# A change to a kernel

A Trainium2 kernel in raw Bass. Each change is traced through the code before it is run; then its result is given, and at the end why.

## The inputs

From the reference program:

~~~python
D_MODEL = 1024
BATCH = 1
SEQ = 256
DEPTH = 2
GRID_W = 64
CTX_LEN = 256
A_HEADS = 8
A_KV_HEADS = 2
A_HEAD_DIM = 64
ROPE_THETA = 10000.0
Q_BLOCK = 128
B_HEADS = 4
B_HEAD_DIM = 128
B_CHUNK = 128
B_CONV = 3
POOL_WINDOWS = (2, 4, 8, 16)
POOL_GROUP = D_MODEL // 4
N_EXPERTS = 16
EC_FACTOR = 2
D_EXPERT = 1024
NORM_EPS = 1e-6
A_Q = A_HEADS * A_HEAD_DIM
A_KV = A_KV_HEADS * A_HEAD_DIM
B_W = B_HEADS * B_HEAD_DIM
N_GATES = 2 * 2 * B_HEADS
EVEN_IN = A_Q + 2 * A_KV + 4 * B_W + N_GATES
MIX_W = A_Q + B_W
EVEN_SPLITS = (A_Q, A_Q + A_KV, A_Q + 2 * A_KV, A_Q + 2 * A_KV + B_W, A_Q + 2 * A_KV + 2 * B_W,
               A_Q + 2 * A_KV + 3 * B_W, A_Q + 2 * A_KV + 4 * B_W)
N_EVEN = (DEPTH + 1) // 2
N_ODD = DEPTH // 2
CHUNK = 64
D_FF = 2816
A_HEADS_2 = 4
A_QK_DIM = 64
A_V_DIM = 2 * A_QK_DIM
A_WIDTH = A_HEADS_2 * A_V_DIM
A_COLS = 3 * A_WIDTH
B_HEAD_DIM_2 = 64
B_WIDTH = D_MODEL - A_WIDTH
B_HEADS_2 = B_WIDTH // B_HEAD_DIM_2
B_DECAY_RANK = 64
B_A_RANK = 64
def setup_inputs(seed=0):
    out = dict(first_inputs(seed))
    for name, value in second_inputs(seed + 1).items():
        if name != "x":
            out[name + "_2"] = value
    return out
def setup_inputs(seed=0):
    import zlib
    import numpy as np
    out = dict(_drawn_inputs(seed))
    spreads = {}
    factors = {'g_norm1': 3.933,
     'g_qnorm': 8.0,
     'g_knorm': 8.0,
     'g_hnorm': 5.078,
     'rwkv_w_up_2': 8.0,
     'g_norm2': 4.744}
    for name, (base, spread) in spreads.items():
        noise = np.random.default_rng([zlib.crc32(name.encode()), seed]).standard_normal(out[name].shape)
        drawn = base * np.exp(spread * noise) if base else spread * noise
        out[name] = __import__('jax').numpy.asarray(drawn.astype(out[name].dtype))
    for name, factor in factors.items():
        out[name] = (out[name] * factor).astype(out[name].dtype)
    return out
~~~

## The kernel

This version passes the check below. Parts that the changes do not touch are left out, as marked.

~~~python
from contextlib import ExitStack
import numpy as np
import concourse.bass as bass
from concourse import mybir
F32 = mybir.dt.float32
F32R = mybir.dt.float32r
U32 = mybir.dt.uint32
ALU = mybir.AluOpType
ACT = mybir.ActivationFunctionType
AX = mybir.AxisListType.X
D = 1024
T = 256
EPS = 1e-6
SLOT = 4096
NEG = 1e30
# ... lines 16 to 20 left out
    at, n = {}, 0
    for name, k in (("cc", 16), ("g1", 16), ("g2", 16), ("bm", 96), ("nrm", 48), ("conv", 24), ("bgate", 1),
                    ("mu", 14), ("vec", 28)):
        at[name] = n
        n += k
    return at, n
def shape_constants():
# ... lines 28 to 43 left out
    rows = (np.arange(256) // 64).astype(f)
# ... lines 45 to 74 left out
    bias = np.where(allowed[None], -slopes[:, None, None] * np.abs(t[:, None] - t[None, :])[None], -NEG).astype(f)
# ... lines 76 to 93 left out
class Events:
    def __init__(self, nc, ctx):
        self.nc, self.ctx = nc, ctx
        self.sems, self.count, self.total, self.value = {}, {}, {}, {}
# ... lines 98 to 101 left out
    def up(self, name, *key, by=1):
        self.count[name] = self.count.get(name, 0) + by
        if key:
            assert not self.total or self.value[(name, *key)] == (name, self.count[name]), (name, key)
            self.value[(name, *key)] = (name, self.count[name])
        return self.sem(name), by
    def alias(self, name, *key):
        self.value[key] = (name, self.count[name])
    def at(self, *key):
        name, n = self.value.get(key, (None, 0))
        assert name or not self.total, key
        return (self.sem(name), n) if name else None
    def last(self, name):
        n = self.count.get(name, 0)
        return (self.sem(name), n) if n else None
    def end(self, *names):
        return [(self.sem(n), self.total[n]) for n in names if n in self.total]
# ... lines 119 to 123 left out
    def wait_ge(self, *events):
        need = {}
        for sem, n in (x for x in events if x is not None):
            if n > self.seen.get(sem.num, 0):
                need[sem.num] = (sem, max(n, need.get(sem.num, (sem, 0))[1]))
        for num, (sem, n) in need.items():
            self.e.wait_ge(sem, n)
            self.seen[num] = n
# ... lines 132 to 136 left out
class Psum:
    def __init__(self, ps):
        self.ps, self.bank = ps, {}
# ... lines 140 to 142 left out
    def take(self, ids, key, *freed):
        n = self.turn.get(ids, 0)
        self.turn[ids] = n + 1
        b = ids[n % len(ids)]
        self.bank[key] = b
        before = self.freed.get(b, ())
        self.freed[b] = freed
        return self.ps[:, b, :], before
    def of(self, *key):
        return self.ps[:, self.bank.get(key, 0), :]
class Ring:
    def __init__(self, tiles, E):
        self.tiles, self.E = tiles, E
# ... lines 156 to 158 left out
        self.turn, self.before = {}, {}
    def take(self, ids, name):
        n = self.turn.get(ids, 0)
        self.turn[ids] = n + 1
        i = ids[n % len(ids)]
        self.slot[name] = i
        before = self.before.get(i)
        self.before[i] = name
        return self.tiles[i], before, f"slot{i}"
    def of(self, name):
        return self.tiles[self.slot.get(name, 0)]
# ... lines 170 to 174 left out
    def at(self, name, at, shape, dt=F32):
        self.names[name] = self.names.get(name, 0) + 1
        if self.names[name] > 1:
            name = f"{name}{self.names[name]}"
        n = int(np.prod(shape))
        a = self.nc.alloc_sbuf_tensor_at(name, [128, n], dt, offset=self.base + 4 * at)[:, :]
        axes = "abcdef"[:len(shape)]
        if len(shape) > 1:
            a = a.rearrange(f"p ({' '.join(axes)}) -> p {' '.join(axes)}", **dict(zip(axes[:-1], shape[:-1])))
        return a
    def take(self, name, *shape, dt=F32):
        self.top = -(-self.top // 8) * 8
        a = self.at(name, self.top, shape, dt)
        self.top += int(np.prod(shape))
        assert self.top <= self.n, (name, self.top, self.n)
        return a
def mm(e, out, pairs, start=True, stop=True):
    n = len(pairs)
    for i, (l, r) in enumerate(pairs):
        ins = e.matmul(out, l, r, start=start and i == 0, stop=stop and i == n - 1, skip_group_check=True)
    return ins
# ... lines 196 to 212 left out
def every8(a, k):
    return a.rearrange("p (q k) -> p k q", k=8)[:, k, :]
def halves(a):
    return [a[:, 0, :], a[:, 1, :]]
def heads4(a):
    return a.rearrange("p (h d) -> p h d", h=4)
class Shared:
    def __init__(self, nc, ctx, I, out):
        self.nc, self.I, self.out = nc, I, out
        self.E = Events(nc, ctx)
        base = -(-nc.sbuf_base // 32) * 32
        ctx.enter_context(nc.sbuf_tensor("slab", [128, 53200 + 8], F32))
# ... lines 225 to 228 left out
        self.M = Memory(nc, base + 4 * 6 * SLOT, 53200 - 6 * SLOT)
        self.extra = self.M.n - 2 * SLOT
        self.R = Ring([ring[:, i, :] for i in range(6)] + [self.M.at(f"ring{i}", self.extra + i * SLOT, (SLOT,)) for i in range(2)], self.E)
        self.ps = ctx.enter_context(nc.psum_tensor("ps", [128, 8, 512], F32))
        self.B = Psum(self.ps)
        M = self.M
        self.X = M.take("X", 2, D)
# ... lines 236 to 238 left out
        M.top = -(-M.top // 8) * 8
        self.base_tile = k
        self.ident, self.iota = k[:, 0:128], k[:, 128:384]
        self.iota_p = [k[:, 384:385], k[:, 385:386]]
        self.eps, self.eps_ln, self.onecol = k[:, 386:387], k[:, 387:388], k[:, 388:389]
        self.bones, self.ones = k[:, 400:528], k[:, 656:784]
        self.keep = M.top
        self.router = [M.take(f"router{i}", 8, 16) for i in range(2)]
        self.gate = M.take("gate", 2, D)
        self.colm = [M.take(f"colm{i}", 48, 2) for i in range(2)]
        self.AC = [M.take(f"AC{i}", 2, 8, 2) for i in range(2)]
        self.at_pr = M.top
        self.PR = M.take("mod_rows", 2, 512)
# ... lines 252 to 257 stand in the diff
    def restart(self):
        self.E.restart()
# ... lines 260 to 268 left out
    def act_rms(self, a, w, sem, key, src, junk, st, n, *ready):
        E = self.E
        w.wait_ge(*ready)
        a.activation(junk, src, ACT.Square, accum_out=st[:, 0:1]).then_inc(*E.up(sem))
        w.wait_ge(E.last(sem))
        a.activation(st[:, 1:2], st[:, 0:1], ACT.Sqrt, scale=1.0 / n, bias=self.eps).then_inc(*E.up(sem, "root", *key))
    def dve_rms(self, v, w, sem, key, root, out, src, st, *ready):
        E = self.E
        w.wait_ge(root)
        v.reciprocal(st[:, 1:2], st[:, 1:2]).then_inc(*E.up(sem))
        w.wait_ge(E.last(sem), *ready)
        v.tensor_scalar(out, src, st[:, 1:2], None, ALU.mult).then_inc(*E.up(sem, "normed", *key))
    def pe_columns(self, e, w, sem, key, rows, nk, ids, evac, *ready, first=0, of=lambda a, k: a[:, k * 128:(k + 1) * 128]):
        E = self.E
        for kc in range(first, nk, 2):
            ps, free = self.B.take(ids, (sem, "col", *key, kc), (evac[kc // 2 % 2], "col", *key, kc))
            w.wait_ge(*(E.at(*f) for f in free), *ready)
            for u in range(2):
                for tt in range(2):
                    ins = e.transpose(ps[:, (2 * u + tt) * 128:(2 * u + tt + 1) * 128],
                                      of(rows[tt], kc + u), self.ident)
            ins.then_inc(*E.up(sem, "col", *key, kc))
    def dve_columns(self, v, w, sem, key, dst, pe, scale=None, shift=None, nk=8, off=0):
        E = self.E
        for kc in range(0, nk, 4):
            ps = self.B.of(pe, "col", *key, kc)
            w.wait_ge(E.at(pe, "col", *key, kc))
            if scale is None:
                v.tensor_copy(dst[:, kc:kc + 2, off:off + 256], ps.rearrange("p (a b) -> p a b", a=2)).then_inc(*E.up(sem, "col", *key, kc))
                continue
            for u in range(2):
                ins = v.tensor_scalar(dst[:, kc + u, off:off + 256], ps[:, u * 256:(u + 1) * 256], scale(kc + u), shift(kc + u),
                                      ALU.mult, ALU.add)
            ins.then_inc(*E.up(sem, "col", *key, kc))
    def act_columns(self, a, w, sem, key, dst, pe, scale=None, shift=None, nk=8, off=0):
        E = self.E
        for kc in range(2, nk, 4):
            ps = self.B.of(pe, "col", *key, kc)
            w.wait_ge(E.at(pe, "col", *key, kc))
            if scale is None:
                a.activation(dst[:, kc:kc + 2, off:off + 256], ps.rearrange("p (a b) -> p a b", a=2), ACT.Copy).then_inc(
                    *E.up(sem, "col", *key, kc))
                continue
            for u in range(2):
                ins = a.activation(dst[:, kc + u, off:off + 256], ps[:, u * 256:(u + 1) * 256], ACT.Identity,
                                   scale=scale(kc + u), bias=shift(kc + u))
            ins.then_inc(*E.up(sem, "col", *key, kc))
    def columns_done(self, dve, act, key, nk=8):
        return [self.E.at((dve, act)[kc // 2 % 2], "col", *key, kc) for kc in range(0, nk, 2)]
    def act_column_parts(self, a, w, sem, key, hi, pe, scale):
        E = self.E
# ... lines 320 to 326 left out
        E = self.E
# ... lines 328 to 336 left out
class Seam:
    Y_BANKS = (4, 6)
    def __init__(self, S):
        self.S = S
        M = S.M
# ... lines 342 to 347 left out
        self.st = M.take("seam_st", 2, 16)
        self.at_h = M.top
# ... lines 350 to 352 left out
        E = self.S.E
# ... lines 354 to 365 left out
        S, E, st = self.S, self.S.E, self.st[:, t, 8 * (what == "pre"):8 * (what == "pre") + 8]
# ... lines 367 to 375 left out
        S, E = self.S, self.S.E
# ... lines 377 to 379 left out
        S = self.S
        self.act_sums(a, w, "pre", n, t, 1.0 / D, S.eps, lambda hf: S.X[:, t, self.half(hf)], lambda hf: [self.S.E.at(*x(t, hf))])
    def act_high(self, a, w, n, t, at):
        S, E, B = self.S, self.S.E, self.S.B
        for k in range(8):
            ps = B.of("seam", n, t, k // 2)
            w.wait_ge(E.at("seam_pe", "col", n, t, k // 2))
            a.activation(self.HH[:, k, 128 * t:128 * t + 128], ps[:, 128 * (k % 2):128 * (k % 2) + 128], ACT.Copy,
                         scale=S.col("nrm", 1, 8 * at + k)).then_inc(*E.up("seam_act", "high", n, t, k))
    def x_of(self, n):
        return lambda t, hf: ("seam_dve", "x", n, t, hf)
# ... lines 391 to 405 left out
        E = self.S.E
# ... lines 407 to 411 left out
        S, E, st = self.S, self.S.E, self.st[:, t, 4:5]
# ... lines 413 to 419 left out
        S, E, st = self.S, self.S.E, self.st[:, t, 12:13]
# ... lines 421 to 425 left out
        S, E, B = self.S, self.S.E, self.S.B
# ... lines 427 to 444 left out
        S = self.S
# ... lines 446 to 451 left out
    def pe(self, e, w, n, t):
        S, E, B = self.S, self.S.E, self.S.B
        for pair in range(4):
            ps, free = B.take((0, 1, 2, 3), ("seam", n, t, pair), ("seam_dve", "low", n, t, 2 * pair + 1))
            w.wait_ge(*(E.at(*f) for f in free), E.at("seam_dve", "diagonal", n, t))
            for q in range(2):
                k = 2 * pair + q
                ins = e.matmul(ps[:, 128 * q:128 * q + 128], S.X[:, t, 128 * k:128 * k + 128], self.DG[:, t, :], start=True, stop=True,
                               skip_group_check=True)
            ins.then_inc(*E.up("seam_pe", "col", n, t, pair))
    def pe_rows(self, e, w, n, t, out, wh, wl):
        E, r = self.S.E, slice(128 * t, 128 * t + 128)
# ... lines 464 to 471 left out
class Parts:
    def __init__(self, S, buffers, loads):
        self.S, self.buffers = S, buffers
        self.names, self.n = [x[0] for x in loads], {x[0]: x[1] for x in loads}
        self.high, self.before, last = {}, {}, {}
        for at, (name, _, allowed) in enumerate(loads):
# ... lines 478 to 481 left out
        for at, name in enumerate(self.names):
# ... lines 483 to 488 left out
        S, n = self.S, self.n[name]
        return S.R.of(name)[:, 0:n], self.buffers[self.high[name]][:, 0:n], S.ring_r[:, S.R.slot.get(name, 0), 0:n]
    def of(self, name, k):
        _, hi, lo = self.views(name)
        return hi.rearrange("p (k n) -> p k n", k=k), lo.rearrange("p (k n) -> p k n", k=k)
    def ready(self, name):
        return self.S.E.at("split_dve", name, 1)
    def act(self, a, w, name):
        E = self.S.E
        s, hi, _ = self.views(name)
        n, before = self.n[name], self.before[name]
# ... lines 500 to 504 left out
        E = self.S.E
# ... lines 506 to 519 left out
def sp_columns(S, sp, w, ids, name, W, c0, n):
    s, before, sem = S.R.take(ids, name)
# ... lines 522 to 525 left out
def sp_neighbours(S, sp, w, ids, name, W, k0):
    s, before, sem = S.R.take(ids, name)
# ... lines 528 to 530 left out
def sp_rows(S, sp, w, ids, name, W, k0, nk):
    s, before, sem = S.R.take(ids, name)
# ... lines 533 to 538 left out
        self.S = S
    def sp(self, sp, w):
        S, E = self.S, self.S.E
# ... lines 542 to 544 left out
        S, E = self.S, self.S.E
# ... lines 546 to 552 left out
    def pool(self, g, w):
        S, E = self.S, self.S.E
        at = S.col_at["g2"]
        for i in range(2):
            for k in range(8):
                c = at + 8 * i + k
                g.dma_start(S.g2[16 * k:16 * k + 16, i, :], S.I["vc"][:, c:c + 1].rearrange("(a b) c -> a (b c)", b=8),
                            allow_slow_non_contiguous=True).then_inc(*E.up("second", by=16))
            g.dma_start(S.b2[:, i, :, :], S.I["b_mod"][i:i + 1, 3072:5120].rearrange("a (w p k) -> (a p) w k", w=2, k=8)).then_inc(*E.up("second", by=16))
    def dve(self, v, w):
        S, E = self.S, self.S.E
        w.wait_ge(*E.end("const"))
        v.memset(S.sc, 0.0).then_inc(*E.up("mod_dve", "zero"))
        v.tensor_reduce(S.pick, S.ident.rearrange("p (j c) -> p c j", j=4)[:, 0:2, :], AX, ALU.add).then_inc(*E.up("mod_dve", "pick"))
class Modulation:
    SECOND = (6, 7, 8, 9)
    def __init__(self, S):
        self.S = S
# ... lines 571 to 574 left out
        S, E = self.S, self.S.E
        i, blk = self.blocks[n]
        ps, free = S.B.take(ids, ("mod", n), ("mod_dve", "column", n))
# ... lines 578 to 586 left out
        S, E = self.S, self.S.E
        blk = self.blocks[n][1]
        ps, row = S.B.of("mod", n), S.PR[:, n % 2, :]
# ... lines 590 to 598 left out
        S, E = self.S, self.S.E
        i, blk = self.blocks[n]
        ps = S.B.of("mod", n)
# ... lines 602 to 611 left out
        E = self.S.E
# ... lines 613 to 617 left out
        S, E = self.S, self.S.E
# ... lines 619 to 623 left out
        S, E = self.S, self.S.E
# ... lines 625 to 629 left out
    def pe_gate(self, e, w, i, which, ids, *ready, by=None):
        S, E = self.S, self.S.E
        for hf in range(2):
            ps, free = S.B.take(ids, ("gate", i, which, hf), by[hf] if by else ((f"mod_act", f"mod_dve")[hf], "gate", i, which))
            w.wait_ge(*(E.at(*f) for f in free), *ready)
            for q in range(4):
                t = 24 * which + 16 + 4 * hf + q
                ins = e.matmul(ps[:, 128 * q:128 * q + 128], S.colm[i][:, t, 0:1].broadcast_to([128, 128]), S.ident, start=True, stop=True,
                               skip_group_check=True)
            ins.then_inc(*E.up("mod_pe", "gate", i, which, hf))
    def act_gate(self, a, w, i, which):
        S, E = self.S, self.S.E
        w.wait_ge(E.at("mod_pe", "gate", i, which, 0))
        a.activation(S.gate[:, which, 0:512], S.B.of("gate", i, which, 0), ACT.Copy).then_inc(*E.up("mod_act", "gate", i, which))
    def dve_gate(self, v, w, i, which):
        S, E = self.S, self.S.E
        w.wait_ge(E.at("mod_pe", "gate", i, which, 1))
        v.tensor_copy(S.gate[:, which, 512:1024], S.B.of("gate", i, which, 1)).then_inc(*E.up("mod_dve", "gate", i, which))
# ... lines 648 to 658 left out
    def pe_rest(self, e, w):
        E = self.S.E
        rest = self.rest()
        for at in range(len(rest) + 1):
# ... lines 663 to 667 left out
                w.wait_ge(E.at("mod_act", "row", n))
                self.pe_sums(e, n)
            yield
# ... lines 671 to 676 stand in the diff
            if at:
                self.dve_column(v, w, rest[at - 1][0])
            yield
        for which in range(2):
            self.dve_gate(v, w, 0, which)
            yield
# ... lines 683 to 689 stand in the diff
        for n, _ in self.rest():
            w.wait_ge(E.at("mod_pe", "product", n), E.at("mod_pe", "turned", n - 2))
            a.activation(S.PR[:, n % 2, :], S.B.of("mod", n), ACT.Copy).then_inc(*E.up("mod_act", "row", n))
# ... lines 693 to 700 left out
class Even:
    SLOTS = (0, 1, 2)
    def __init__(self, S, mod):
        self.S, self.mod = S, mod
        M = S.M
        self.top = M.top
        self.stat = M.take("ev_stat", 96)
# ... lines 708 to 721 left out
        M.top = -(-M.top // 8) * 8
# ... lines 723 to 725 left out
        self.HT = self.QK
        at2 = M.top
        self.XN, self.CTX = M.take("ev_XN", 2, D), M.take("CTX", 2, D)
        self.junk = self.QK[:, 0:4, :].rearrange("p (a b) c -> p a (b c)", a=2)
        M.top = at2
        self.RAW = M.take("RAW", 8, 512)
        M.top = at2
# ... lines 733 to 748 left out
        M.top = self.top
# ... lines 750 to 754 left out
        at = names.index(("in", c0)) + 1
        return names[at] if at < len(names) else None
    def sp(self, sp, w):
        S, E = self.S, self.S.E
# ... lines 759 to 766 left out
    def pe(self, e, w):
        S, E, B = self.S, self.S.E, self.S.B
        six = (0, 1, 2, 3, 4, 5)
        ev = ("even_dve", "even_act")
        normed = {x: [E.at("even_dve", "normed", x, t) for t in range(2)] for x in ("lat", "ctx")}
# ... lines 772 to 780 left out
        ps, free = B.take(six, ("gates",), ("even_dve", "gates"))
# ... lines 782 to 820 left out
        S, E, B = self.S, self.S.E, self.S.B
        for (c0, n), tiles, by, what in self.row_forms():
# ... lines 823 to 833 left out
    def pe_gates(self, e, w):
        S, E, B = self.S, self.S.E, self.S.B
# ... lines 836 to 843 left out
        R = slice(0, 36)
        for n, (src, by) in enumerate(((self.BB, "even_dve"), (self.G16, "even_act"))):
# ... lines 846 to 851 left out
        ps, free = B.take(four, ("ends",), ("even_dve", "ends"))
# ... lines 853 to 863 left out
        S, E, B = self.S, self.S.E, self.S.B
# ... lines 865 to 884 left out
        S, E, B = self.S, self.S.E, self.S.B
# ... lines 886 to 916 left out
    def rows(self):
        return self.MT[:, 4:8, :].rearrange("p (a b) c -> p a (b c)", a=2)
    def turned(self):
        E = self.S.E
# ... lines 921 to 926 left out
        E = self.S.E
        return [E.at("even_dve", "gatecol", 0), E.at("even_act", "gatecol", 1), E.at("even_act", "kr", 2), E.at("even_dve", "kr", 3),
                E.at("even_act", "v", 3), E.at("even_pool", "one"), E.at("even_dve", "ends"), E.at("even_act", "ws"), E.at("even_pe", "o", 3)]
    def pe_lanes(self, e, w):
        S, E, B = self.S, self.S.E, self.S.B
        R = slice(0, 36)
# ... lines 933 to 963 left out
        S, E, B = self.S, self.S.E, self.S.B
        ps, free = B.take((2,), ("hm", h), ("lane_act", "hmt", h))
# ... lines 966 to 970 left out
        S, E, B = self.S, self.S.E, self.S.B
# ... lines 972 to 981 left out
        A, C = S.scale_of(0, 0), S.shift_of(0, 0)
# ... lines 983 to 993 left out
        for first, lo, nxt in ((4, 0, 2), (0, 256, 3)):
# ... lines 995 to 1000 left out
                v.tensor_scalar(d, s, w1, None, ALU.mult).then_inc(*E.up("even_dve"))
                w.wait_ge(E.last("even_dve"))
                v.scalar_tensor_tensor(d[:, :, 1:256], s[:, :, 0:255], w0, d[:, :, 1:256], ALU.mult, ALU.add).then_inc(*E.up("even_dve"))
                w.wait_ge(E.last("even_dve"))
                v.scalar_tensor_tensor(d[:, :, 0:255], s[:, :, 1:256], w2, d[:, :, 0:255], ALU.mult, ALU.add).then_inc(*E.up("even_dve", "conv", j))
# ... lines 1006 to 1016 left out
                v.tensor_tensor(S.X[:, t, sl], S.X[:, t, sl], self.tmp[:, half, :], ALU.add).then_inc(*E.up("even_dve", "x", half, t))
    def dve_rows(self, v, w):
        S, E, B = self.S, self.S.E, self.S.B
        for n, ((c0, cols), tiles, by, what) in enumerate(self.row_forms()):
# ... lines 1021 to 1028 left out
                    v.tensor_copy(self.VA[:, t, :], ps[:, 128:256]).then_inc(*E.up("even_dve", "kv", t))
                yield
    def dve_gates(self, v, w):
        S, E, B = self.S, self.S.E, self.S.B
# ... lines 1033 to 1039 left out
            v.tensor_copy(straight(dst[32:36, :]), flip(ps[32:36, :])).then_inc(*E.up("even_dve", "pick", n))
        yield
        R = slice(0, 36)
        w.wait_ge(E.last("even_dve"))
        v.scalar_tensor_tensor(BB[R, :], LF[R, :], -1.0, LF[R, :], ALU.mult, ALU.max).then_inc(*E.up("even_dve", "absf"))
        w.wait_ge(E.at("even_act", "lnf"))
        v.scalar_tensor_tensor(LF[R, :], LF[R, :], 0.0, BB[R, :], ALU.min, ALU.subtract).then_inc(*E.up("even_dve"))
# ... lines 1047 to 1049 left out
        v.tensor_tensor_scan(BB[R, :], one, LF[R, :], 0.0, ALU.mult, ALU.add).then_inc(*E.up("even_dve"))
        w.wait_ge(E.last("even_dve"))
        v.tensor_tensor(IG[R, :], IG[R, :], BB[R, :], ALU.subtract).then_inc(*E.up("even_dve"))
# ... lines 1053 to 1220 left out
    def act(self, a, w):
# ... lines 1222 to 1227 left out
        A, C = S.scale_of(0, 0), S.shift_of(0, 0)
# ... lines 1229 to 1269 left out
    def act_gates(self, a, w):
        S, E, B = self.S, self.S.E, self.S.B
        R = slice(0, 36)
# ... lines 1273 to 1375 left out
    def pool_loads(self, g):
# ... lines 1377 to 1384 left out
        for i in range(2):
            g.dma_start(S.router[i], S.I["w_router"][i].rearrange("(p k) e -> p k e", k=8)).then_inc(*E.up("routers", by=16))
    def pool(self, g, w):
        S, E = self.S, self.S.E
        for j in range(4, 8):
            w.wait_ge(E.at("even_act", "qk", j))
            g.tensor_scalar(self.QK[:, j, :], self.QK[:, j, :], 128.0 ** -0.5, None, ALU.mult).then_inc(*E.up("even_pool", "k", j))
        g.memset(self.V1[:, :, :, 128:129], 1.0).then_inc(*E.up("even_pool", "one"))
        w.wait_ge(E.at("even_dve", "conv", 3))
        g.memset(self.IG, 0.0)
        g.memset(self.LF, 0.0).then_inc(*E.up("even_pool", "zero"))
        rope = self.rope[:, 0, :, :].unsqueeze(2)
        w.wait_ge(E.at("att_dve", "normed", 0))
        g.tensor_tensor(self.T1[:, 0:256].rearrange("p (t h d) -> p t h d", t=2, h=2), self.KA[:, 2:4, :, 0, :], rope.broadcast_to([128, 2, 2, 64]),
                        ALU.mult).then_inc(*E.up("att_pool", "cos", 0))
        w.wait_ge(E.at("att_dve", "normed", 1))
        g.tensor_tensor(self.T1.rearrange("p (t h d) -> p t h d", t=2, h=8), self.QA.rearrange("p t (h d) -> p t h d", h=8),
                        rope.broadcast_to([128, 2, 8, 64]), ALU.mult).then_inc(*E.up("att_pool", "cos", 1))
MOE = ("moe_pe", "moe_dve", "moe_act", "moe_pool")
class Moe:
    SLOTS = (0, 3, 4, 5, 1, 2, 6, 7)
    def __init__(self, S, mod):
# ... lines 1407 to 1409 left out
        self.XS = M.take("XS", 8, 512)
        at_x = M.top
        self.XN = M.take("moe_XN", 2, D)
# ... lines 1413 to 1429 stand in the diff
        self.GU = [ps[:, 0, 0:256], ps[:, 1, 0:256]]
        self.O = [ps[:, 2, :], ps[:, 3, :]]
# ... lines 1432 to 1435 left out
    def halves_of(self, n):
        for which, name in enumerate(("w_exp_gate", "w_exp_up")):
            for hk in range(2):
                yield which, name, hk
    def sp(self, sp, w, i):
        S, E = self.S, self.S.E
        for n in range(16):
            for which, name, hk in self.halves_of(n):
                if i == 0 and n == 0 and which == 0 and hk == 1:
                    w.wait_ge(E.at("lane_pe", "num", 7), E.at("att_pe", "o", 7))
                if i == 0 and n == 1 and which == 0 and hk == 0:
                    w.wait_ge(E.at("even_dve", "x", 1, 1))
# ... lines 1448 to 1487 stand in the diff
                W = S.R.of(load).rearrange("p (k n) -> p k n", k=4)
                w.wait_ge(S.R.loaded(load), E.at("moe_dve", "act", i, n - 1) if n else None)
                for k in range(4):
                    for j in range(4):
                        ins = e.matmul(self.GU[which][32 * j:32 * j + 32, :], self.XS[:, 4 * hk + k, 32 * n:32 * n + 32],
                                       W[:, k, 256 * j:256 * j + 256], start=hk == 0 and k == 0, stop=hk == 1 and k == 3, skip_group_check=True)
                ins.then_inc(*E.up("moe_pe", "gu", i, n, which, hk))
# ... lines 1495 to 1497 left out
            for hk in range(2):
# ... lines 1499 to 1501 left out
                for hf in range(2):
                    for j in range(4):
                        kk = 4 * hk + j
                        ins = e.matmul(self.O[hf][32 * j:32 * j + 32, :], self.AT[:, kk, :], W[:, j, 512 * hf:512 * hf + 512],
                                       start=hk == 0, stop=hk == 1, skip_group_check=True)
                ins.then_inc(*E.up("moe_pe", "down", i, n, hk))
                E.alias("moe_pe", "used", load)
# ... lines 1509 to 1514 stand in the diff
        for t in range(2):
            for hf in range(2):
                ins = e.matmul(self.Y[:, 2 * t + hf, :], self.GR[:, n, t * 128:(t + 1) * 128], self.OS[:, hf * 512:(hf + 1) * 512],
                               start=n == 0, stop=n == 15, skip_group_check=True)
        ins.then_inc(*E.up("moe_pe", "comb", i, n))
    def dve(self, v, w, i):
        S, E, B = self.S, self.S.E, self.S.B
# ... lines 1522 to 1538 stand in the diff
        v.tensor_tensor(self.AF, self.AF, stat[:, 14:16].unsqueeze(2).broadcast_to([128, 2, 16]), ALU.mult).then_inc(*E.up("moe_dve", "softmax", i))
        r = slice(0, 16)
# ... lines 1541 to 1572 stand in the diff
        for n in range(16):
            w.wait_ge(E.at("moe_act", "silu", i, n), E.at("moe_pe", "gu", i, n, 1, 1))
            v.tensor_tensor(self.AA, self.SG, self.GU[1], ALU.mult).then_inc(*E.up("moe_dve", "act", i, n))
            w.wait_ge(E.at("moe_dve", "act", i, n), E.at("moe_pe", "down", i, n - 1, 1) if n else None)
            v.transpose(self.AT, self.AA.rearrange("p (c k) -> p k c", k=8)).then_inc(*E.up("moe_dve", "at", i, n))
            w.wait_ge(E.at("moe_pe", "down", i, n, 1), E.at("moe_pe", "comb", i, n - 1) if n else None)
            for hf in range(2):
                sl = slice(512 * hf, 512 * hf + 512)
                ins = v.tensor_tensor(self.OS[:, sl], self.O[hf], S.gate[:, 1, sl], ALU.mult)
            ins.then_inc(*E.up("moe_dve", "os", i, n))
        w.wait_ge(E.at("moe_pe", "comb", i, 15))
        for t in range(2):
            for hf in range(2):
# ... lines 1586 to 1624 stand in the diff
        self.S, self.mod, self.moe = S, mod, moe
        M = S.M
        M.top = S.after_first
        self.XN = M.take("mix_XN", 2, D)
        self.HT = M.take("mix_HT", 8, 256)
        self.U = M.take("U", 2, D)
# ... lines 1631 to 1635 left out
    def pe(self, e, w):
# ... lines 1637 to 1641 left out
        for half in range(2):
            W = S.R.of(("odd", half)).rearrange("p (k n) -> p k n", k=8)
            for t in range(2):
                ps, free = B.take(ids, ("u", half, t), (("mix_act", "mix_dve")[t], "u", half, t))
                w.wait_ge(*(E.at(*f) for f in free), S.R.loaded(("odd", half)), *S.columns_done("mix_dve", "mix_act", ("h",)))
                mm(e, ps, [(self.HT[:, k, t * 128:(t + 1) * 128], W[:, k, :]) for k in range(8)]).then_inc(*E.up("mix_pe", "u", half, t))
            E.alias("mix_pe", "used", ("odd", half))
        for c in range(0, 8, 2):
            ps, free = B.take(ids, ("mean", c), (("mix_act", "mix_dve")[c // 2 % 2], "mean", c))
            w.wait_ge(*(E.at(*f) for f in free), *E.end("pool_const"), E.at("mix_act", "u", 1, 0), E.at("mix_dve", "u", 1, 1))
# ... lines 1652 to 1662 left out
    def dve(self, v, w):
# ... lines 1664 to 1667 left out
        A, C = S.scale_of(1, 0), S.shift_of(1, 0)
# ... lines 1669 to 1690 left out
    def act(self, a, w):
# ... lines 1692 to 1697 left out
        A, C = S.scale_of(1, 0), S.shift_of(1, 0)
# ... lines 1699 to 1739 left out
class Ffn:
# ... lines 1741 to 1752 left out
    def sp(self, sp, w, s, ids):
# ... lines 1754 to 1756 left out
        for blk in range(11):
            slot, before, sem = S.R.take(ids, ("gu", s, blk))
# ... lines 1759 to 1766 left out
    def pool(self, g, w, s, n):
        S, E = self.S, self.S.E
        i, j = self.where(s)
        self.seam.load_row(g, w, n, i, 1 + 4 * j)
        for f in range(2, 22):
            w.wait_ge(E.at("ffn_act", "ah", s, f))
            g.tensor_tensor(self.AL[:, f, :], self.SG[:, f % 4, :], self.AH[:, f, :].bitcast(F32), ALU.subtract).then_inc(*E.up("ffn_pool", "low", s, f))
# ... lines 1774 to 1866 left out
class Rwkv:
# ... lines 1868 to 2030 left out
    def pe_rwkv(self, e, w):
        S, E, B = self.S, self.S.E, self.S.B
        four = (0, 1, 2, 3)
        D_, A_ = "rwk_dve", "rwk_act"
# ... lines 2035 to 2149 left out
    def pe_chunks(self, e, w):
        E, B = self.S.E, self.S.B
        D_, A_ = "rwk_dve", "rwk_act"
# ... lines 2153 to 2754 left out
    def pool(self, g, w):
        S, E = self.S, self.S.E
        self.seam.load_row(g, w, 5, 1, 3)
        w.wait_ge(E.at("ffn_pe", "y", 2, 1, 1))
        g.dma_start(self.DC, S.I["k_decay"].rearrange("p (a b c) -> p a b c", a=4, b=2)).then_inc(*E.up("ret_const", by=16))
# ... lines 2760 to 2796 left out
class Kernel:
# ... lines 2798 to 2891 left out
    def gpsimd(self, g):
        S, E, w = self.S, self.S.E, Waits(g)
# ... lines 2894 to 2899 stand in the diff
        self.ffn.pool(g, w, 1, 3)
        self.ffn.pool(g, w, 2, 4)
# ... lines 2902 to 2957 left out
~~~

## The check

Each version is built for the chip and then run in the instruction-level simulator with its race detector on. The run must end, and the outputs must be finite and agree with the reference within bounds. A version can fail by a data race, a semaphore race, a deadlock, NaN or inf, wrong values, a read of memory that it has not written, or a refusal by the build. The simulator fills memory that was never written with NaN and refuses most reads of bytes that still belong to an earlier tile.

## Change 1, to the kernel above

~~~diff
--- before.py
+++ after.py
@@ -252,6 +252,7 @@
         self.at_sc = M.top
         self.sc = M.take("sc", 8, 32)
         self.pick = M.take("pick", 8)[:, 0:2]
+        self.rconst = M.take("rconst", 2, 16)
         self.root = M.take("root", 8)
         self.g2, self.b2 = M.take("g2", 2, 8), M.take("b2", 2, 2, 8)
         self.after_first = M.top
@@ -671,6 +672,13 @@
         for which in range(2):
             self.pe_gate(e, w, 0, which, (1, 7), E.at("mod_dve", "column", 6 * which + 5))
             yield
+        S = self.S
+        ps, free = S.B.take((1, 7), ("rconst",), ("mod_dve", "rconst"))
+        w.wait_ge(*(E.at(*f) for f in free), *E.end("routers"), E.at("mod_dve", "column", 23))
+        for i in range(2):
+            ins = mm(e, ps[:, 16 * i:16 * i + 16], [(S.colm[i][:, 24 + k, 0:1].broadcast_to([128, 128]), S.router[i][:, k, :]) for k in range(8)])
+        ins.then_inc(*E.up("mod_pe", "rconst"))
+        yield
     def dve_rest(self, v, w):
         rest = self.rest()
         for at in range(len(rest) + 1):
@@ -683,7 +691,12 @@
         self.dve_scale(v, w, 0, 1)
         for which in range(2):
             self.dve_scale(v, w, 1, which)
-        self.S.E.alias("mod_dve", "mod_rest")
+        S, E = self.S, self.S.E
+        w.wait_ge(E.at("mod_pe", "rconst"), E.last("mod_dve"))
+        v.tensor_copy(S.rconst.rearrange("p a b -> p (a b)"), S.B.of("rconst")[:, 0:32]).then_inc(*E.up("mod_dve", "rconst"))
+        for i in range(2):
+            v.tensor_tensor(S.router[i], S.router[i], S.AC[i][:, 1, :, 0:1].broadcast_to([128, 8, 16]), ALU.mult).then_inc(*E.up("mod_dve", "router", i))
+        E.alias("mod_dve", "mod_rest")
         yield
     def act_rest(self, a, w):
         S, E = self.S, self.S.E
@@ -1413,17 +1426,17 @@
         at_h = M.top
         self.HT = M.take("moe_HT", 8, 256)
         self.GR = M.at("GR", at_x, (16, 256))
-        self.CUR, self.MI, self.REP = (M.at(n, at_h + 512 * i, s) for i, (n, s) in enumerate((("CUR", (2, 256)), ("MI", (16, 32)), ("REP", (128,)))))
+        self.CUR, self.MI, self.REP = M.at("CUR", at_h, (4, 256)), M.at("MI", at_h + 1024, (2, 16, 16)), M.at("REP", at_h + 1536, (2, 128))
         at_b = M.top
         self.XH, self.XL = M.take("XH", 2, D, dt=F32R), M.take("XL", 2, D, dt=F32R)
         self.at_small = M.top
-        self.AF = M.take("AF", 2, 16)
+        self.AF, self.LG = M.take("AF", 2, 16), M.take("LG", 2, 16)
         self.stat = M.take("moe_stat", 24)
         self.VL, self.IX, self.IF = (M.take(n, 32) for n in ("VL", "IX", "IF"))
         self.IC, self.VCOL = M.take("IC", 16), M.take("VCOL", 16)
         self.SG, self.AA = M.take("SG", 256), M.take("AA", 256)
         assert M.top <= S.extra
-        self.PN = M.at("PN", S.at_pr, (2, 512), F32R)
+        self.PN = M.at("PN", S.at_pr, (2, 2, 256), F32R)
         self.OS, self.AT = M.at("OS", S.at_pr, (D,)), M.at("AT", S.at_sc, (8, 32))
         self.junk = [self.XS[:, 2 * t:2 * t + 2, :].rearrange("p a b -> p (a b)") for t in range(2)]
         ps = S.ps
@@ -1448,40 +1461,45 @@
                 sp_neighbours(S, sp, w, self.SLOTS, (name, i, n, hk), S.I[name][i, n], 4 * hk)
             for hk in range(2):
                 sp_neighbours(S, sp, w, self.SLOTS, ("w_exp_down", i, n, hk), S.I["w_exp_down"][i, n], 4 * hk)
-    def x_before(self, i, t):
-        return self.S.E.at(*(("mix_dve", "x", t, 1) if i else ("even_dve", "x", 1, t)))
     def before(self, i):
         return [*self.S.E.end(*EVEN, *LANES, *ATT), self.S.E.at("mod_rest"), self.S.E.at("mod_act", "gate", 0, 1)] if i == 0 else self.S.E.end(*MIX)
     def pe(self, e, w, i):
         S, E, B = self.S, self.S.E, self.S.B
-        six = (0, 1, 2, 3, 4, 5)
         r = slice(0, 16)
-        S.pe_columns(e, w, "moe_pe", ("h", i), halves(self.XN), 8, six, ("moe_dve", "moe_act"),
-                     *(E.at("moe_dve", "normed", "h", i, t) for t in range(2)), of=every8)
-        lg, free = B.take(six, ("logits", i), ("moe_act", "exp", i))
-        w.wait_ge(*(E.at(*f) for f in free), *E.end("routers"), *S.columns_done("moe_dve", "moe_act", ("h", i)))
-        for t in range(2):
+        for t in range(2):
+            w.wait_ge(*(E.at(*x) for x in self.x_of(i, t)))
+            for u in range(2):
+                ps, free = B.take(((2, 4), (5, 6))[t], ("xt", i, t, u), (("moe_act", "moe_dve")[t], "xt", i, t, u))
+                w.wait_ge(*(E.at(*f) for f in free))
+                for q in range(4):
+                    ins = e.transpose(ps[:, 128 * q:128 * q + 128], every8(S.X[:, t, :], 4 * u + q), S.ident)
+                ins.then_inc(*E.up("moe_pe", "xt", i, t, u))
+        lg, free = B.take((7,), ("logits", i), ("moe_dve", "logits", i))
+        w.wait_ge(*(E.at(*f) for f in free), E.at("mod_dve", "router", i))
+        for t in range(2):
+            w.wait_ge(*(E.at(("moe_act", "moe_dve")[t], "xt", i, t, u) for u in range(2)))
             ins = mm(e, lg[:, 16 * t:16 * t + 16], [(self.HT[:, k, t * 128:(t + 1) * 128], S.router[i][:, k, :]) for k in range(8)])
         ins.then_inc(*E.up("moe_pe", "logits", i))
-        ps, free = B.take(six, ("aff", i), ("moe_dve", "aff", i))
+        ps, free = B.take((6,), ("aff", i), ("moe_dve", "aff", i))
         w.wait_ge(*(E.at(*f) for f in free), E.at("moe_dve", "softmax", i))
         for t in range(2):
             ins = e.transpose(ps[0:16, t * 128:(t + 1) * 128], self.AF[:, t, :], S.ident)
         ins.then_inc(*E.up("moe_pe", "aff", i))
-        ps, free = B.take(six, ("tokens", i), ("moe_dve", "pick", i))
-        w.wait_ge(*(E.at(*f) for f in free), E.at("moe_dve", "diagonal", i))
-        e.matmul(ps, S.ones[r, :], self.MI[r, :, :].rearrange("p a b -> p (a b)"), start=True, stop=True, skip_group_check=True).then_inc(
-            *E.up("moe_pe", "tokens", i))
-        for k in range(8):
-            if k < 2:
-                what = ("index", "value")[k]
-                ps, free = B.take(six, (what, i), ("moe_dve", what, i))
-                w.wait_ge(*(E.at(*f) for f in free), E.at("moe_dve", "rep", what, i))
-                e.transpose(ps[:, 0:16], self.REP[r, :], S.ident[r, 0:16]).then_inc(*E.up("moe_pe", what, i))
-            ps, free = B.take(six, ("xs", i, k), (("moe_act", "moe_dve")[k % 2], "xs", i, k))
-            w.wait_ge(*(E.at(*f) for f in free), E.at("moe_dve", "pick", i), E.at("moe_dve", "xl", i, 1))
-            mm(e, ps, [(every8(x[:, t, :], k), self.PN[:, t, :]) for t in range(2) for x in (self.XH, self.XL)]).then_inc(*E.up("moe_pe", "xs", i, k))
-        w.wait_ge(*(E.at(("moe_act", "moe_dve")[k % 2], "xs", i, k) for k in range(8)))
+        for c in range(2):
+            ps, free = B.take((4, 5), ("tokens", i, c), ("moe_dve", "pick", i, c))
+            w.wait_ge(*(E.at(*f) for f in free), E.at("moe_dve", "diagonal", i, c))
+            e.matmul(ps[:, 0:256], S.ones[r, :], self.MI[r, c, :, :].rearrange("p a b -> p (a b)"), start=True, stop=True, skip_group_check=True).then_inc(
+                *E.up("moe_pe", "tokens", i, c))
+            for k in range(8):
+                ps, free = B.take((0, 1, 2, 3), ("xs", i, c, k), (self.by(c, k), "xs", i, c, k))
+                w.wait_ge(*(E.at(*f) for f in free), E.at("moe_dve", "pick", i, c), E.at("moe_pool", "xl", i, 1))
+                mm(e, ps[:, 0:256], [(every8(x[:, t, :], k), self.PN[:, t, c, :]) for t in range(2) for x in (self.XH, self.XL)]).then_inc(
+                    *E.up("moe_pe", "xs", i, c, k))
+        for what in ("index", "value"):
+            ps, free = B.take((6, 7), (what, i), ("moe_dve", what, i))
+            w.wait_ge(*(E.at(*f) for f in free), E.at("moe_dve", "rep", what, i))
+            e.transpose(ps[:, 0:16], self.REP[r, int(what == "value"), :], S.ident[r, 0:16]).then_inc(*E.up("moe_pe", what, i))
+        w.wait_ge(*(E.at(self.by(c, k), "xs", i, c, k) for c in range(2) for k in range(8)))
         for n in range(16):
             for which, name, hk in self.halves_of(n):
                 load = (name, i, n, hk)
@@ -1509,6 +1527,12 @@
         self.pe_combine(e, w, i, 15)
         for b in range(8):
             B.freed[b] = (("moe_dve", "act", i, 15) if b < 2 else ("moe_dve", "os", i, 15) if b < 4 else ("moe_dve", "x", i, 1),)
+    def x_of(self, i, t):
+        return [("mix_dve", "x", t, 1) if i else ("even_dve", "x", 1, t)]
+    def by(self, c, k):
+        return "moe_dve" if c and k % 2 else "moe_act"
+    def rows(self, i, c, k):
+        return self.XS[:, k, :].rearrange("p (e c j) -> p c e j", c=2, j=16)[:, c, :, :]
     def pe_combine(self, e, w, i, n):
         E = self.S.E
         w.wait_ge(E.at("moe_dve", "os", i, n), E.at("moe_dve", "gr", i))
@@ -1522,17 +1546,20 @@
         w.wait_ge(*self.before(i))
         A, C = S.scale_of(i, 1), S.shift_of(i, 1)
         stat = self.stat
-        for t in range(2):
-            S.dve_rms(v, w, "moe_dve", ("h", i, t), E.at("moe_act", "root", "h", i, t), self.XN[:, t, :], S.X[:, t, :], S.root[:, 2 * t:2 * t + 2])
-        S.dve_columns(v, w, "moe_dve", ("h", i), self.HT, "moe_pe", lambda k: A(k, 0), lambda k: C(k, 0))
-        for t in range(2):
-            w.wait_ge(E.at("moe_act", "xh", i, t))
-            v.tensor_tensor(self.XL[:, t, :], self.XN[:, t, :], self.XH[:, t, :].bitcast(F32), ALU.subtract).then_inc(*E.up("moe_dve", "xl", i, t))
-        lg = B.of("logits", i)
-        w.wait_ge(E.at("moe_pe", "logits", i))
-        v.tensor_reduce(stat[:, 8:10], lg[:, 0:32].rearrange("p (t e) -> p t e", t=2), AX, ALU.max).then_inc(*E.up("moe_dve"))
+        for u in range(2):
+            w.wait_ge(E.at("moe_pe", "xt", i, 1, u))
+            v.tensor_copy(self.HT[:, 4 * u:4 * u + 4, 128:256], heads4(B.of("xt", i, 1, u))).then_inc(*E.up("moe_dve", "xt", i, 1, u))
+        for t in range(2):
+            st = S.root[:, 2 * t + 1:2 * t + 2]
+            w.wait_ge(E.at("moe_act", "root", "h", i, t))
+            v.reciprocal(st, st).then_inc(*E.up("moe_dve", "norm", i, t))
+        w.wait_ge(E.at("moe_pe", "logits", i), E.last("moe_dve"))
+        for t in range(2):
+            ins = v.scalar_tensor_tensor(self.LG[:, t, :], B.of("logits", i)[:, 16 * t:16 * t + 16], S.root[:, 2 * t + 1:2 * t + 2], S.rconst[:, i, :],
+                                         ALU.mult, ALU.add)
+        ins.then_inc(*E.up("moe_dve", "logits", i))
         w.wait_ge(E.last("moe_dve"))
-        v.tensor_scalar(stat[:, 10:12], stat[:, 8:10], -1.0, None, ALU.mult).then_inc(*E.up("moe_dve", "max", i))
+        v.tensor_reduce(stat[:, 10:12], self.LG, AX, ALU.max, negate=True).then_inc(*E.up("moe_dve", "max", i))
         w.wait_ge(E.at("moe_act", "exp", i))
         v.reciprocal(stat[:, 14:16], stat[:, 12:14]).then_inc(*E.up("moe_dve"))
         w.wait_ge(E.last("moe_dve"))
@@ -1541,32 +1568,23 @@
         w.wait_ge(E.at("moe_pe", "aff", i))
         v.tensor_copy(self.CUR[r, 0, :], B.of("aff", i)[r, 0:256]).then_inc(*E.up("moe_dve", "aff", i))
         for q in range(4):
-            cur, nxt = self.CUR[r, q % 2, :], self.CUR[r, (q + 1) % 2, :]
-            v8, i8 = self.VL[r, 8 * q:8 * q + 8], self.IX[r, 8 * q:8 * q + 8].bitcast(U32)
-            w.wait_ge(E.last("moe_dve"))
-            v.max(v8, cur).then_inc(*E.up("moe_dve"))
-            w.wait_ge(E.last("moe_dve"))
-            v.max_index(i8, v8, cur)
-            v.match_replace(nxt, v8, cur, -1.0).then_inc(*E.up("moe_dve"))
-        w.wait_ge(E.last("moe_dve"))
-        v.tensor_copy(self.IF[r, :], self.IX[r, :].bitcast(U32)).then_inc(*E.up("moe_dve"))
-        w.wait_ge(E.last("moe_dve"))
-        v.tensor_tensor(self.MI[r, :, :], self.IF[r, :].unsqueeze(1).broadcast_to([16, 16, 32]),
-                        S.ident[r, 0:16].unsqueeze(2).broadcast_to([16, 16, 32]), ALU.mult).then_inc(*E.up("moe_dve", "diagonal", i))
+            self.dve_largest(v, w, i, q)
+            if q % 2:
+                self.dve_tokens(v, w, i, q // 2)
+            if q == 2:
+                self.dve_pick(v, w, i, 0)
         self.dve_repeat(v, w, i, "index", self.IF)
-        w.wait_ge(E.at("moe_pe", "tokens", i))
-        for t in range(2):
-            ins = v.tensor_scalar(self.PN[:, t, :], B.of("tokens", i), S.iota_p[t], None, ALU.is_equal)
-        ins.then_inc(*E.up("moe_dve", "pick", i))
+        self.dve_repeat(v, w, i, "value", self.VL)
+        self.dve_pick(v, w, i, 1)
+        for k in range(1, 8, 2):
+            w.wait_ge(E.at("moe_pe", "xs", i, 1, k))
+            v.tensor_scalar(self.rows(i, 1, k), B.of("xs", i, 1, k)[:, 0:256].rearrange("p (e j) -> p e j", j=16), A(k, 0), C(k, 0), ALU.mult, ALU.add).then_inc(
+                *E.up("moe_dve", "xs", i, 1, k))
         w.wait_ge(E.at("moe_pe", "index", i))
         v.tensor_copy(self.IC, B.of("index", i)[:, 0:16]).then_inc(*E.up("moe_dve", "index", i))
-        self.dve_repeat(v, w, i, "value", self.VL)
         w.wait_ge(E.at("moe_pe", "value", i))
         v.tensor_copy(self.VCOL, B.of("value", i)[:, 0:16]).then_inc(*E.up("moe_dve", "value", i))
-        for k in range(1, 8, 2):
-            w.wait_ge(E.at("moe_pe", "xs", i, k))
-            v.tensor_scalar(self.XS[:, k, :], B.of("xs", i, k), A(k, 0), C(k, 0), ALU.mult, ALU.add).then_inc(*E.up("moe_dve", "xs", i, k))
-        w.wait_ge(E.at("moe_dve", "value", i))
+        w.wait_ge(E.at("moe_dve", "value", i), E.at("moe_pool", "xl", i, 1))
         for n in range(16):
             ins = v.tensor_scalar(self.GR[:, n, :], S.iota, self.IC[:, n:n + 1], self.VCOL[:, n:n + 1], ALU.is_equal, ALU.mult)
         ins.then_inc(*E.up("moe_dve", "gr", i))
@@ -1586,39 +1604,79 @@
                 sl = slice(512 * hf, 512 * hf + 512)
                 ins = v.tensor_tensor(S.X[:, t, sl], S.X[:, t, sl], self.Y[:, 2 * t + hf, :], ALU.add)
             ins.then_inc(*E.up("moe_dve", "x", i, t))
+    def dve_largest(self, v, w, i, q):
+        E, r = self.S.E, slice(0, 16)
+        cur, v8 = self.CUR[r, q, :], self.VL[r, 8 * q:8 * q + 8]
+        w.wait_ge(E.last("moe_dve"))
+        v.max(v8, cur).then_inc(*E.up("moe_dve", "max8", i, q))
+        if q < 3:
+            w.wait_ge(E.last("moe_dve"))
+            v.match_replace(self.CUR[r, q + 1, :], v8, cur, -1.0).then_inc(*E.up("moe_dve"))
+    def dve_tokens(self, v, w, i, c):
+        S, E, r = self.S, self.S.E, slice(0, 16)
+        for q in (2 * c, 2 * c + 1):
+            w.wait_ge(E.at("moe_dve", "max8", i, q))
+            ins = v.max_index(self.IX[r, 8 * q:8 * q + 8].bitcast(U32), self.VL[r, 8 * q:8 * q + 8], self.CUR[r, q, :])
+        ins.then_inc(*E.up("moe_dve"))
+        h = slice(16 * c, 16 * c + 16)
+        w.wait_ge(E.last("moe_dve"))
+        v.tensor_copy(self.IF[r, h], self.IX[r, h].bitcast(U32)).then_inc(*E.up("moe_dve"))
+        w.wait_ge(E.last("moe_dve"))
+        v.tensor_tensor(self.MI[r, c, :, :], self.IF[r, h].unsqueeze(1).broadcast_to([16, 16, 16]),
+                        S.ident[r, 0:16].unsqueeze(2).broadcast_to([16, 16, 16]), ALU.mult).then_inc(*E.up("moe_dve", "diagonal", i, c))
+    def dve_pick(self, v, w, i, c):
+        S, E, B = self.S, self.S.E, self.S.B
+        w.wait_ge(E.at("moe_pe", "tokens", i, c))
+        for t in range(2):
+            ins = v.tensor_scalar(self.PN[:, t, c, :], B.of("tokens", i, c)[:, 0:256], S.iota_p[t], None, ALU.is_equal)
+        ins.then_inc(*E.up("moe_dve", "pick", i, c))
     def dve_repeat(self, v, w, i, what, src):
         r = slice(0, 16)
-        v.tensor_copy(self.REP[r, :].rearrange("p (a b) -> p a b", a=4), src[r, :].unsqueeze(1).broadcast_to([16, 4, 32])).then_inc(
+        v.tensor_copy(self.REP[r, int(what == "value"), :].rearrange("p (a b) -> p a b", a=4), src[r, :].unsqueeze(1).broadcast_to([16, 4, 32])).then_inc(
             *self.S.E.up("moe_dve", "rep", what, i))
     def act(self, a, w, i):
         S, E, B = self.S, self.S.E, self.S.B
         A, C = S.scale_of(i, 1), S.shift_of(i, 1)
         stat = self.stat
         for t in range(2):
-            S.act_rms(a, w, "moe_act", ("h", i, t), S.X[:, t, :], self.junk[t], S.root[:, 2 * t:2 * t + 2], D, self.x_before(i, t))
-        w.wait_ge(*self.before(i))
-        S.act_columns(a, w, "moe_act", ("h", i), self.HT, "moe_pe", lambda k: A(k, 0), lambda k: C(k, 0))
-        for t in range(2):
-            w.wait_ge(E.at("moe_dve", "normed", "h", i, t))
+            S.act_rms(a, w, "moe_act", ("h", i, t), S.X[:, t, :], self.junk[t], S.root[:, 2 * t:2 * t + 2], D, *(E.at(*x) for x in self.x_of(i, t)))
+            if t == 0:
+                w.wait_ge(*self.before(i))
+                for u in range(2):
+                    w.wait_ge(E.at("moe_pe", "xt", i, 0, u))
+                    a.activation(self.HT[:, 4 * u:4 * u + 4, 0:128], heads4(B.of("xt", i, 0, u)), ACT.Copy).then_inc(*E.up("moe_act", "xt", i, 0, u))
+        for t in range(2):
+            w.wait_ge(E.at("moe_dve", "norm", i, t))
+            a.activation(self.XN[:, t, :], S.X[:, t, :], ACT.Copy, scale=S.root[:, 2 * t + 1:2 * t + 2]).then_inc(*E.up("moe_act", "xn", i, t))
+        for t in range(2):
+            if t:
+                w.wait_ge(E.at("moe_dve", "max", i))
+                for u in range(2):
+                    ins = a.activation(self.AF[:, u, :], self.LG[:, u, :], ACT.Exp, bias=stat[:, 10 + u:11 + u], accum_out=stat[:, 12 + u:13 + u])
+                ins.then_inc(*E.up("moe_act", "exp", i))
+            w.wait_ge(E.at("moe_act", "xn", i, t))
             a.activation(self.XH[:, t, :], self.XN[:, t, :], ACT.Copy).then_inc(*E.up("moe_act", "xh", i, t))
-        w.wait_ge(E.at("moe_dve", "max", i))
-        for t in range(2):
-            ins = a.activation(self.AF[:, t, :], B.of("logits", i)[:, 16 * t:16 * t + 16], ACT.Exp, bias=stat[:, 10 + t:11 + t],
-                               accum_out=stat[:, 12 + t:13 + t])
-        ins.then_inc(*E.up("moe_act", "exp", i))
-        for k in range(0, 8, 2):
-            w.wait_ge(E.at("moe_pe", "xs", i, k))
-            a.activation(self.XS[:, k, :], B.of("xs", i, k), ACT.Identity, scale=A(k, 0), bias=C(k, 0)).then_inc(*E.up("moe_act", "xs", i, k))
+        for c in range(2):
+            for k in range(8):
+                if self.by(c, k) == "moe_act":
+                    w.wait_ge(E.at("moe_pe", "xs", i, c, k))
+                    a.activation(self.rows(i, c, k), B.of("xs", i, c, k)[:, 0:256].rearrange("p (e j) -> p e j", j=16), ACT.Identity, scale=A(k, 0),
+                                 bias=C(k, 0)).then_inc(*E.up("moe_act", "xs", i, c, k))
         if i == 0:
-            w.wait_ge(E.at("moe_dve", "gr", 0), E.at("moe_pe", "xs", 0, 7))
+            w.wait_ge(E.at("moe_dve", "gr", 0), E.at("moe_pe", "xs", 0, 1, 7))
             I = S.I
             a.dma_start(self.BD, I["k_band"].rearrange("p (a b c) -> p a b c", a=4, b=2)).then_inc(*E.up("pool_const", by=16))
             a.dma_start(self.WG, I["w_pool_grp"][0].rearrange("g (k p) n -> p g k n", p=128)).then_inc(*E.up("pool_const", by=16))
             a.dma_start(self.SPG, I["s_pool"][0:1, :].broadcast_to([128, D])).then_inc(*E.up("pool_const", by=16))
-        w.wait_ge(E.at("moe_dve", "gr", i), E.at("moe_pe", "xs", i, 7))
+        w.wait_ge(E.at("moe_dve", "gr", i), E.at("moe_pe", "xs", i, 1, 7))
         for n in range(16):
             w.wait_ge(E.at("moe_pe", "gu", i, n, 0, 1), E.at("moe_dve", "act", i, n - 1) if n else None)
             a.activation(self.SG, self.GU[0], ACT.Silu).then_inc(*E.up("moe_act", "silu", i, n))
+    def pool(self, g, w, i):
+        E = self.S.E
+        for t in range(2):
+            w.wait_ge(E.at("moe_act", "xh", i, t))
+            g.tensor_tensor(self.XL[:, t, :], self.XN[:, t, :], self.XH[:, t, :].bitcast(F32), ALU.subtract).then_inc(*E.up("moe_pool", "xl", i, t))
 MIX = ("mix_pe", "mix_dve", "mix_act")
 class PoolMixer:
     def __init__(self, S, mod, moe):
@@ -2894,6 +2952,8 @@
         self.start.pool(g, w)
         self.even.pool_loads(g)
         self.even.pool(g, w)
+        for i in range(2):
+            self.moe.pool(g, w, i)
         w.wait_ge(*E.end("fin_dve"))
         self.ffn.pool(g, w, 0, 1)
         self.rwkv.pool(g, w)
~~~

### Trace

1. The diff, hunk by hunk.
   - Shared: adds `rconst` (2,16), 32 words, after `pick`. `root`, `g2`, `b2` and `after_first` move up 32 words.
   - `pe_rest`: adds a take of banks (1,7) and 16 matmuls of `colm` column 24+k against `router`. It increments `mod_pe`.
   - `dve_rest`: copies `rconst`, scales both `router` tiles in place, then aliases `mod_rest`.
   - Moe buffers: `CUR` (4,256), `MI` (2,16,16), `REP` (2,128), a new `LG`, and `PN` (2,2,256).
   - Moe.pe: transposes raw `X` into banks (2,4) and (5,6). Logits go to 7, aff to 6, tokens to (4,5), xs to 0..3, index and value to (6,7).
   - Moe.dve: new order, with top-8 rounds split into two halves c.
   - Moe.act: writes `XN`, copies the xt parts for t=0 and evicts most of xs.
   - Moe.pool, new: writes `XL`. `gpsimd` calls it for i=0 and 1.

2. Space and aliases. `PR` has 1024 words at `at_pr`; `PN` = 2·2·256 = 1024 and `OS` = 1024 fit it. `AT` = 256 fits `sc` = 256, so neither reaches `rconst`. In the HT area (2048 words), CUR takes 0..1023, MI 1024..1535 and REP 1536..1791. Growth is 32 words in Shared plus 32 for `LG`; the total cannot be formed and the growth is small. PoolMixer restarts at `S.after_first`, above `rconst`, so the constant survives until i=1.

3. Is `router` read unscaled by the rconst matmuls and scaled by the logits? The matmuls wait for `E.end("routers")` and `column` 23. DVE waits `E.at("mod_pe","rconst"), E.last("mod_dve")`, then multiplies. The `E.last` also covers the preceding `dve_scale` writes of `AC`. The logits wait for `("mod_dve","router",i)`. Closed.

4. Does the algebra hold? Logits = root·(x·(A·router)) + shift·router, and `scalar_tensor_tensor` computes (ps·root)+rconst. `pe_gate` places gates at 24·which+16, so columns 24..39 hold the second norm's shift and scale. That 24+k is the shift, in the every8 layout, rests on omitted lines. The `(p k)` view in `b_mod[..., 3072:5120]` and in the router load agrees with it.

5. Could the rconst step deadlock? DVE's last chunk waits for PE's new chunk. PE's chunk needs only `column` 23 (an earlier DVE chunk), the routers and a freed bank. `pool_loads(g)` takes no waits object. Both generators reach that chunk after len(rest)+1+2 yields, so the counts line up. The driver is left out; nothing printed shows it stopping short.

6. PSUM at the MoE start. PE now waits only on `x_of` plus the free events, whereas `normed` formerly brought in `before(i)`. Banks: t=0 takes 2,4; t=1 takes 5,6; logits 7; aff 6 (frees on DVE xt 1,1); tokens 4 (frees on ACT xt 0,1) and 5 (frees on DVE xt 1,0); index 6 (frees on aff); value 7 (frees on logits). For xs, k=0..3 use banks 1, 2, 3, 0, k=4 reuses 1 after `by(0,0)`, and c=1 k=0 reuses bank 1 after c=0 k=4. Two sequential groups in one bank at disjoint columns are complete before the next starts; the Trainium skill's PSUM page makes only groups still open vulnerable to a bit clear. The second round gives the same banks, two takes per pair, and the end of `pe` rewrites `B.freed` for all eight. Earlier users' recorded readers sit in omitted lines, but each printed take names its reader.

7. Does PE read `X` too early? It waits for `even_dve x 1 t`, or `mix_dve x t 1`, the same events ACT's Square used. In Even, counts of half 1 follow half 0, so the earlier half is covered.

8. HT and XN. ACT writes `HT[..., 0:128]` after `before(i)`; DVE writes `[..., 128:256]` after its own opening wait. The logits wait for both engines' xt events. CUR overwrites HT only after `aff`, which follows softmax, which follows logits. XN: ACT writes after `norm`, waits `xn`, makes XH, and Pool waits `xh`. That also orders XL after the earlier tenant through ACT's `before(i)` wait.

9. Top-8 rounds. q=0: `max` reads CUR0 and match_replace writes CUR1. q=1: `E.last` covers it, CUR2 is written, then `max_index` reads CUR0 and CUR1, both still whole because there are four buffers. MI half 0 follows, its inputs behind two `E.last` waits. q=2: `max`, CUR3 written, pick 0. q=3: `max`, then tokens for q=2,3. VL for the value repeat is covered by the `max8` 3 wait. IF is covered by the wait before MI.

10. Could ACT, PE, Pool and DVE lock each other? ACT: rms 0, xt 0, rms 1, norm, xn, xh 0, wait max, exp, xh 1. DVE max needs logits, which need ACT xt 0 and DVE xt 1, both earlier. Pool xl 1 needs xh 1, after exp. PE then does aff, tokens 0, xs c=0 (needs pick 0 and xl 1), tokens 1, xs c=1. DVE pick 0 needs tokens 0 only. DVE pick 1 needs tokens 1, behind xs c=0, drained by ACT alone. PE's xs c=1 needs odd k drained by DVE, which follows pick 1 directly. Index and value come last on both sides, and both repeats were issued before pick 1. No cycle.

11. Index order. Tokens give column 16e+j; `rows` writes XS column 32e+16c+j. At e=15, c=1, j=15 that is 511. This is the old order. ACT writes c=0 for odd k while DVE writes c=1: disjoint 16-word runs. Junk in XS was ACT's, and DVE waited on `root`.

12. GR covers XN and HT, thus CUR, MI and REP. DVE waits for `value` and `moe_pool xl 1`. `value` follows PE's index and value transposes; picks prove that both MI reads ended; `xl` 1 proves that XN is no longer read, ACT's xh included. OS over PN comes after PE finished every xs. For i=1, PN over OS follows DVE's wait on comb 15. The DMA loads of `BD`/`WG` wait for gr and `xs 1,7`; their addresses are omitted.

13. Operand legality. Pool touches only SBUF (XN, XH, XL), and its F32 subtraction resembles `ffn.pool`. The GPSIMD reference forbids PSUM, and none is used. `scalar_tensor_tensor` has one PSUM tensor, within the skill's VectorE limit. ACT.Copy with a pointer scale stands in `act_high`. `negate=True` on the reduce feeds the exp bias with the right sign.

14. Weighing: no certain fault appears. Remaining risk is in omitted lines: the `rest` driver, readers of banks 5..7 before i=0, the space slack and the shift layout. The riskiest new access is GR's overwrite of XN while Pool may still subtract, closed by `w.wait_ge(E.at("moe_dve", "value", i), E.at("moe_pool", "xl", i, 1))`. The forecast is a pass.

Verdict before the run: it passes the check (chance of passing: 81 in 100).

### Result

The version passed the check. It also gave the right result on a Trainium2 chip.

## Why change 1 passed

A near version deadlocked:

~~~text
DeadlockException: Deadlock detected!
simulate(): machine quiescent with 43 timeline(s) still parked — deadlock:
  core 0 I-14699: parked on SemWait { wait: SyncWait { sync_type: semaphore, id: 114, ant_name: Some("moe_pe"), wait_mode: sem_ge_imm, wait_value: Some(25), wait_reg: None }, receive_overhead_ns: 7 }
  core 0 I-16857: parked on SemWait { wait: SyncWait { sync_type: semaphore, id: 114, ant_name: Some("moe_pe"), wait_mode: sem_ge_imm, wait_value: Some(23), wait_reg: None }, receive_overhead_ns: 8 }
[cut]
~~~

From that version to this one:

~~~diff
--- before.py
+++ after.py
@@ -1427,5 +1427,5 @@
         self.HT = M.take("moe_HT", 8, 256)
         self.GR = M.at("GR", at_x, (16, 256))
-        self.CUR, self.MI, self.REP = M.at("CUR", at_h, (4, 256)), M.at("MI", at_h + 1024, (2, 16, 16)), M.at("REP", at_h + 1536, (128,))
+        self.CUR, self.MI, self.REP = M.at("CUR", at_h, (4, 256)), M.at("MI", at_h + 1024, (2, 16, 16)), M.at("REP", at_h + 1536, (2, 128))
         at_b = M.top
         self.XH, self.XL = M.take("XH", 2, D, dt=F32R), M.take("XL", 2, D, dt=F32R)
@@ -1499,5 +1499,5 @@
             ps, free = B.take((6, 7), (what, i), ("moe_dve", what, i))
             w.wait_ge(*(E.at(*f) for f in free), E.at("moe_dve", "rep", what, i))
-            e.transpose(ps[:, 0:16], self.REP[r, :], S.ident[r, 0:16]).then_inc(*E.up("moe_pe", what, i))
+            e.transpose(ps[:, 0:16], self.REP[r, int(what == "value"), :], S.ident[r, 0:16]).then_inc(*E.up("moe_pe", what, i))
         w.wait_ge(*(E.at(self.by(c, k), "xs", i, c, k) for c in range(2) for k in range(8)))
         for n in range(16):
@@ -1575,12 +1575,12 @@
                 self.dve_pick(v, w, i, 0)
         self.dve_repeat(v, w, i, "index", self.IF)
+        self.dve_repeat(v, w, i, "value", self.VL)
         self.dve_pick(v, w, i, 1)
-        w.wait_ge(E.at("moe_pe", "index", i))
-        v.tensor_copy(self.IC, B.of("index", i)[:, 0:16]).then_inc(*E.up("moe_dve", "index", i))
-        self.dve_repeat(v, w, i, "value", self.VL)
         for k in range(1, 8, 2):
             w.wait_ge(E.at("moe_pe", "xs", i, 1, k))
             v.tensor_scalar(self.rows(i, 1, k), B.of("xs", i, 1, k)[:, 0:256].rearrange("p (e j) -> p e j", j=16), A(k, 0), C(k, 0), ALU.mult, ALU.add).then_inc(
                 *E.up("moe_dve", "xs", i, 1, k))
+        w.wait_ge(E.at("moe_pe", "index", i))
+        v.tensor_copy(self.IC, B.of("index", i)[:, 0:16]).then_inc(*E.up("moe_dve", "index", i))
         w.wait_ge(E.at("moe_pe", "value", i))
         v.tensor_copy(self.VCOL, B.of("value", i)[:, 0:16]).then_inc(*E.up("moe_dve", "value", i))
@@ -1633,5 +1633,5 @@
     def dve_repeat(self, v, w, i, what, src):
         r = slice(0, 16)
-        v.tensor_copy(self.REP[r, :].rearrange("p (a b) -> p a b", a=4), src[r, :].unsqueeze(1).broadcast_to([16, 4, 32])).then_inc(
+        v.tensor_copy(self.REP[r, int(what == "value"), :].rearrange("p (a b) -> p a b", a=4), src[r, :].unsqueeze(1).broadcast_to([16, 4, 32])).then_inc(
             *self.S.E.up("moe_dve", "rep", what, i))
     def act(self, a, w, i):
~~~

The tightest place is the order of DVE's drains against PE's takes in the second half. PE issues eight `("xs", i, 1, k)` groups over four banks, and only then the `index` and `value` transposes. `by(c, k)` gives odd k of c=1 to DVE, so k=5 needs the bank that DVE frees at k=1.

This version drains k = 1, 3, 5, 7 directly after `self.dve_pick(v, w, i, 1)` and waits for `E.at("moe_pe", "index", i)` afterwards. Both repeats come earlier, and `REP` has a row for each, so the value repeat cannot overwrite the index source.

In the near version DVE waited for `index` before any drain. Count `moe_pe` for i=0: xt 1 to 4, logits 5, aff 6, tokens 7, xs 8 to 15, tokens 16, xs 17 to 24, index 25. The wait for 25 is DVE's index wait. The wait for 23 is ACT's for k=6. By the code PE stopped before the k=5 group, whose increment would have made 22, with the count at 21, waiting for DVE's k=1 drain; the two printed entries do not show PE's own wait or name the engines. The rule, a cycle of in-order queues through bank reuse, comes from the code, and the message's counts fit it.

The trace in hindsight. The forecast was right. Step 10 decided it: odd k is "drained by DVE, which follows pick 1 directly" and "Index and value come last on both sides". It did not spell out the k=5 reuse of k=1's bank, which makes that order necessary. Steps 4, 5 and 6 rested partly on left-out lines: the shift layout, the `rest` driver and earlier bank readers. Step 6's xs bank numbers also assume where the shared `turn` counter stands; the reuse distance of four does not. The pass settles those doubts for the simulated run, and the chip result adds a right output on hardware.

To carry over. When a change splits a stage and rotates its outputs over a few PSUM banks, check that, before it frees a bank, the draining engine waits for nothing the producer issues from the group that reuses that bank on.
